# Decoder stack: gated FFNs, two attentions, mLSTM, gated linear recurrence, final norm

A Trainium2 kernel in Tile, and a series of changes to it. Each change is traced through the code, then its result is given.

The kernel keeps the residual stream as eight `[128, 512]` tiles `h` and updates them in place through `ffn`, `mixer`, a second `ffn`, `mlstm` and `rglru`, then normalises, transposes and stores. Each fp32 operand of the weight products is split into a high and a low float32r part, and `mm3` sums three products in PSUM. The weights stream through `wload`, and results leave PSUM by VectorE or ScalarE, mostly into tiles of the tags `act` and `chain`. In `mixer`, the list `fill` holds projections, gates and branch products as closures, and `fills` pops them between the attention steps so that TensorE has work. Tile derives every semaphore from the tile accesses; a tile takes a slot at its first write and returns it after its last reader.

## The inputs

The reference program's inputs, by name, type and shape:

~~~text
x: float32 [1, 512, 1024]
ffn1_norm: float32 [1, 1024]
ffn1_w_gate: float32 [1, 1024, 2816]
ffn1_w_up: float32 [1, 1024, 2816]
ffn1_w_down: float32 [1, 2816, 1024]
mix_norm: float32 [1, 1024]
w_in: float32 [1, 1024, 4352]
na_rpb: float32 [1, 8, 15, 31]
sink_logit: float32 [1, 8]
w_branch_a: float32 [1, 512, 1024]
w_branch_b: float32 [1, 512, 1024]
w_out: float32 [1, 1024, 1024]
ffn2_norm: float32 [1, 1024]
ffn2_w_gate: float32 [1, 1024, 2816]
ffn2_w_up: float32 [1, 1024, 2816]
ffn2_w_down: float32 [1, 2816, 1024]
final_norm: float32 [1024]
ln_g_2: float32 [2, 1024]
final_g_2: float32 [1024]
m_w_in_2: float32 [1, 1024, 6152]
m_conv_w_2: float32 [1, 4, 2048]
m_conv_b_2: float32 [1, 2048]
m_w_q_2: float32 [1, 4, 512, 256]
m_w_k_2: float32 [1, 4, 512, 256]
m_w_v_2: float32 [1, 4, 512, 512]
m_b_i_2: float32 [1, 4]
m_b_f_2: float32 [1, 4]
m_norm_w_2: float32 [1, 2048]
m_skip_2: float32 [1, 2048]
m_w_out_2: float32 [1, 2048, 1024]
r_w_in_2: float32 [1, 1024, 3072]
r_conv_w_2: float32 [1, 4, 1536]
r_conv_b_2: float32 [1, 1536]
r_w_a_2: float32 [1, 8, 192, 192]
r_b_a_2: float32 [1, 1536]
r_w_x_2: float32 [1, 8, 192, 192]
r_b_x_2: float32 [1, 1536]
r_lam_2: float32 [1, 1536]
r_w_out_2: float32 [1, 1536, 1024]
~~~

## The kernel

This version passes the check below.

~~~python
from contextlib import ExitStack
import concourse.bass as bass
import concourse.tile as tile
from concourse import mybir
from concourse.masks import make_identity
from concourse._compat import with_exitstack
F32 = mybir.dt.float32
F32R = mybir.dt.float32r
AF = mybir.ActivationFunctionType
ALU = mybir.AluOpType
PSUM = bass.MemoryType.PSUM
P = 128
T = 512
D = 1024
KD = D // P
FF = 2816
KF = FF // P
EPS = 1e-6
NEG = -1e30
BIG = 3e38
WU = 1024
BOOST = 75
EVAC = 100
VEC = {}
_n = 0
for _name, _w in (
    ("g1", 8), ("gm", 8), ("g2", 8), ("gf", 8), ("l0", 8), ("l1", 8), ("fin", 8),
    ("mcw", 64), ("mcb", 16), ("mnw", 16), ("msk", 16),
    ("rcw", 48), ("rcb", 12), ("rba", 12), ("rbx", 12), ("lam", 12),
    ("sink", 8), ("bi", 1), ("bf", 1),
):
    VEC[_name] = (_n, _w)
    _n += _w
NVEC = _n
PAD = 478
@with_exitstack
def kernel_body(ctx: ExitStack, tc: tile.TileContext, a, out):
    nc = tc.nc
    V, S, G, PE = nc.vector, nc.scalar, nc.gpsimd, nc.tensor
    cp = ctx.enter_context(tc.tile_pool(name="cp", bufs=1))
    op = ctx.enter_context(tc.tile_pool(name="op", bufs=1))
    ap = ctx.enter_context(tc.tile_pool(name="ap", bufs=40))
    wp = ctx.enter_context(tc.tile_pool(name="wp", bufs=5))
    sp = ctx.enter_context(tc.tile_pool(name="sp", bufs=32))
    hp = ctx.enter_context(tc.tile_pool(name="hp", bufs=KD))
    rp = ctx.enter_context(tc.tile_pool(name="rp", bufs=2))
    xp = ctx.enter_context(tc.tile_pool(name="xp", bufs=18))
    vp = ctx.enter_context(tc.tile_pool(name="vp", bufs=5))
    pp = ctx.enter_context(tc.tile_pool(name="pp", bufs=4, space=PSUM))
    qp = ctx.enter_context(tc.tile_pool(name="qp", bufs=4, space=PSUM))
    def act_tile(dt=F32):
        return ap.tile([P, T], dt, tag="act", name="act")
    def bank():
        return pp.tile([P, T], F32, tag="bank", name="bank")
    def ctile(dt=F32):
        return xp.tile([P, T], dt, tag="chain", name="chain")
    def cbank():
        return qp.tile([P, T], F32, tag="cbank", name="cbank")
    def small(n):
        return sp.tile([P, 16], F32, tag="small", name="small")[:, :n]
    def f(t):
        return t.bitcast(F32)
    vec = cp.tile([P, NVEC + PAD], F32, tag="vec", name="vec")
    S.dma_start(vec[:, :NVEC], a["vec"])
    def vc(name, i=0, n=None):
        o, w = VEC[name]
        return vec[:, o + i : o + i + (1 if n is None else n)]
    ident = cp.tile([P, P], F32, tag="ident", name="ident")
    make_identity(nc, ident)
    ones = op.tile([P, T], F32, tag="ones", name="ones")
    V.memset(ones, 1.0)
    warm = cp.tile([P, 1], F32, tag="warm", name="warm")
    S.activation(warm, ones[:, :1], AF.Tanh)
    mhalf = cp.tile([P, 16], F32, tag="mhalf", name="mhalf")
    G.memset(mhalf, -0.5)
    def wload(src, cols=WU):
        with tc.high_priority(offset=BOOST):
            raw = wp.tile([P, WU], F32, tag="raw", name="raw", bufs=3)
            nc.sync.dma_start(raw[:, :cols], src)
            hi = wp.tile([P, WU], F32R, tag="hi", name="hi")
            S.copy(hi[:, :cols], raw[:, :cols])
            lo = wp.tile([P, WU], F32R, tag="lo", name="lo")
            V.tensor_tensor(lo[:, :cols], raw[:, :cols], f(hi[:, :cols]), op=ALU.subtract)
        return hi, lo
    with tc.high_priority(offset=1000):
        first = [wload(a["gu1"][0])]
    h = []
    for k in range(KD):
        t = hp.tile([P, T], F32, tag="h", name="h")
        with tc.high_priority(offset=1000):
            nc.sync.dma_start(t, a["xT"][k * P : (k + 1) * P, :])
        h.append(t)
    def mm3(ps, st, mv, start, stop):
        PE.matmul(ps, st[0], mv[0], start=start, stop=False)
        PE.matmul(ps, st[0], mv[1], start=False, stop=False)
        PE.matmul(ps, st[1], mv[0], start=False, stop=stop)
    def cut(pair, sl):
        return pair[0][:, sl], pair[1][:, sl]
    def split(x, mk=act_tile):
        hi = mk(F32R)
        S.copy(hi, x)
        lo = mk(F32R)
        V.tensor_tensor(lo, x, f(hi), op=ALU.subtract)
        return hi, lo
    def rowcol(t):
        return t.rearrange("p (r c) -> p r c", c=64)
    def colrow(t):
        return t.rearrange("p (c r) -> p r c", r=8)
    def operand(x, gain, perm=False):
        xs = []
        for k in range(KD):
            hi, lo = act_tile(F32R), act_tile(F32R)
            xi, hv, lv = (rowcol(x[k]), colrow(hi), colrow(lo)) if perm else (x[k], hi, lo)
            with tc.high_priority(offset=200):
                S.activation(hv, xi, AF.Copy, scale=gain[:, k : k + 1])
                V.scalar_tensor_tensor(lv, xi, gain[:, k : k + 1], f(hv), op0=ALU.mult, op1=ALU.subtract)
            xs.append((hi, lo))
        return xs
    def group(w, xs, ps=None, start=True, stop=True, base=0):
        if ps is None:
            ps = bank()
        n = len(xs)
        for k in range(n):
            c = (base + k) * P
            mm3(ps, cut(w, slice(c, c + P)), xs[k], start and k == 0, stop and k == n - 1)
        return ps
    def sumsq(x, perm=False, gain=None, fuse=False):
        acc = None
        for k in range(KD):
            sq = ctile()
            S.activation(sq, x[k], AF.Square, scale=1.0 if gain is None else gain[:, k : k + 1])
            if k == KD - 1:
                if fuse:
                    break
                t = ctile() if perm else sq
                v = (colrow(t), rowcol(sq), rowcol(acc)) if perm else (t, sq, acc)
                V.tensor_tensor(*v, op=ALU.add)
                sq = t
            elif k:
                V.tensor_tensor(sq, sq, acc, op=ALU.add)
            acc = sq
        ps = cbank()
        for b in range(4):
            c = slice(b * P, (b + 1) * P)
            PE.matmul(ps[:, b : b + 1], acc[:, c], ones[:, :1], start=True, stop=not fuse)
            if fuse:
                PE.matmul(ps[:, b : b + 1], sq[:, c], ones[:, :1], start=False, stop=True)
        return ps[:, :4]
    def rstd(ms):
        rs = small(4)
        V.tensor_scalar(rs, ms, 1.0 / D, EPS, op0=ALU.mult, op1=ALU.add)
        G.tensor_tensor(rs, rs, mhalf[:, :4], op=ALU.pow)
        return rs
    def rows(rs):
        ps = cbank()
        for b in range(4):
            PE.transpose(ps[:, b * P : (b + 1) * P], rs[:, b : b + 1].to_broadcast([P, P]), ident)
        rb = rp.tile([P, T], F32, tag="rb", name="rb")
        V.tensor_copy(rb, ps)
        return rb
    def stats(x, perm=False):
        rs = rstd(sumsq(x, perm))
        return rs, rows(rs)
    def silu2(ps, rb):
        g = act_tile()
        with tc.high_priority(offset=EVAC):
            V.tensor_tensor(g, ps, rb, op=ALU.mult)
        th = act_tile()
        S.activation(th, g, AF.Tanh, scale=0.5)
        s = act_tile()
        V.scalar_tensor_tensor(s, th, 1.0, g, op0=ALU.add, op1=ALU.mult)
        return s
    def ffn(x, gain, gu, dn, pre=None):
        xs = operand(x, gain)
        pre = pre or [wload(gu[0])]
        pre = [group(pre[n] if n < len(pre) else wload(gu[n]), xs, (bank if n < 2 else cbank)()) for n in range(4)]
        _, rb = stats(x)
        for k0 in range(0, KF, 8):
            k1 = min(KF, k0 + 8)
            pr = []
            for j in range(k0, k1):
                pg, pu = pre[2 * j : 2 * j + 2] if j < 2 else [group(wload(gu[2 * j + i]), xs) for i in range(2)]
                s = silu2(pg, rb)
                u = act_tile()
                with tc.high_priority(offset=EVAC):
                    V.tensor_tensor(u, pu, rb, op=ALU.mult)
                V.tensor_tensor(u, u, s, op=ALU.mult)
                pr.append(split(u))
            for o in range(KD):
                w = wload(dn[o][:, k0 * P : k1 * P], (k1 - k0) * P)
                ps = group(w, pr)
                with tc.high_priority(offset=EVAC):
                    V.scalar_tensor_tensor(x[o], ps, 0.25, x[o], op0=ALU.mult, op1=ALU.add)
    ffn(h, vc("g1", 0, 8), a["gu1"], a["dn1"], first)
    def mixer(x):
        xs = operand(x, vc("gm", 0, 8), perm=True)
        win = a["win"]
        pre = [group(wload(win[4 * (n % 2) + n // 2]), xs, (bank if n < 2 else cbank)()) for n in range(4)]
        rs, rb = stats(x, perm=True)
        def q_group(i):
            ps = pre[2 * i] if i < 2 else group(wload(win[i]), xs)
            t = act_tile()
            with tc.high_priority(offset=EVAC):
                V.scalar_tensor_tensor(t, ps, 0.125, rb, op0=ALU.mult, op1=ALU.mult)
            return t
        def k_group(i):
            ps = pre[2 * i + 1] if i < 2 else group(wload(win[4 + i]), xs)
            t = act_tile()
            with tc.high_priority(offset=EVAC):
                V.tensor_tensor(t, ps, rb, op=ALU.mult)
            return t
        def v_groups():
            vps = [bank() for _ in range(4)]
            for kk in range(4):
                w = wload(win[8 + kk])
                for b in range(4):
                    for j in range(2):
                        k = 2 * kk + j
                        mm3(vps[b], cut(xs[k], slice(b * P, b * P + P)), cut(w, slice(j * T, (j + 1) * T)),
                            k == 0, k == KD - 1)
            for b in range(4):
                t = vp.tile([P, T + 32], F32, tag="v", name="v")
                with tc.high_priority(offset=EVAC):
                    S.activation(t[:, :T], vps[b], AF.Copy, scale=rs[:, b : b + 1])
                va.append(t)
        rope_t = {}
        def rope_tables():
            for i in range(2):
                t = act_tile()
                S.dma_start(t, a["rope"][i])
                rope_t[i] = t
        def rope(ps, scale):
            t = act_tile()
            with tc.high_priority(offset=EVAC):
                V.scalar_tensor_tensor(rowcol(t), colrow(ps), scale, colrow(rb), op0=ALU.mult, op1=ALU.mult)
            r = act_tile()
            for q in range(4):
                s = q ^ 1
                nc.sync.dma_start(r[32 * q : 32 * q + 32, :], t[32 * s : 32 * s + 32, :])
            V.tensor_tensor(t, t, rope_t[0], op=ALU.mult)
            V.tensor_tensor(r, r, rope_t[1], op=ALU.mult)
            V.tensor_tensor(t, t, r, op=ALU.add)
            return t
        def kb_group():
            rope_tables()
            bk.append(rope(group(wload(win[16]), xs), 1.0))
        def qb_group(i):
            bq.append(rope(group(wload(win[12 + i]), xs), 0.125))
        def vb_group():
            ps = group(wload(win[17]), xs)
            t = act_tile()
            with tc.high_priority(offset=EVAC):
                V.tensor_tensor(rowcol(t), colrow(ps), colrow(rb), op=ALU.mult)
            pv = bank()
            for b in range(4):
                PE.transpose(pv[:, b * P : (b + 1) * P], t[:, b * P : (b + 1) * P], ident)
            vb = act_tile()
            S.copy(vb, pv)
            bv.append(vb)
        def gate(i):
            ps = group(wload(win[i]), xs)
            g = act_tile()
            with tc.high_priority(offset=EVAC):
                V.tensor_tensor(g, ps, rb, op=ALU.mult)
            S.activation(g, g, AF.Tanh, scale=0.5)
            return g
        def branch(br, o2, gts, y):
            w = wload(br[o2])
            for j in range(2):
                ps = group(w, y, base=4 * j)
                g = gts[2 * o2 + j]
                with tc.high_priority(offset=EVAC):
                    V.scalar_tensor_tensor(g, g, 1.0, ps, op0=ALU.add, op1=ALU.mult)
        def softmax(ps, n, e, bt, nm, sm, i, init):
            sx = ctile()
            V.tensor_tensor_reduce(sx[:, :n], ps, bt, scale=-1.0, scalar=init, op0=ALU.add, op1=ALU.min,
                                   accum_out=nm[:, i : i + 1])
            S.activation(e, sx[:, :n], AF.Exp, bias=nm[:, i : i + 1], scale=-1.0, accum_out=sm[:, i : i + 1])
        qc, kc, va, bk, bq, bv, ga, gb, ya, yb = ([] for _ in range(10))
        bias = {}
        def bias_tile(i):
            if i not in bias:
                bias[i] = ctile()
                S.dma_start(bias[i], a["bias"][i])
        def na_scores(i, hf):
            bias_tile(i)
            if hf:
                bias_tile(4 + i // 2)
            wid = (256, 256) if hf == 0 else (256, 128)
            pss = [cbank() for _ in range(2)]
            ros = [slice(64 * e, 64 * e + 64) for e in range(2)]
            for j in range(2):
                b = 2 * hf + j
                for e, ro in enumerate(ros):
                    pj = pss[e][:, 256 * j : 256 * j + wid[j]]
                    if b < 3:
                        PE.matmul(pj, qc[i][ro, 64 + 128 * b : 192 + 128 * b], kc[i][ro, 128 * b : 128 * b + 256],
                                  start=True, stop=True)
                    else:
                        PE.matmul(pj[0:64], qc[i][ro, 0:64], kc[i][ro, 0:128], start=True, stop=True)
                        PE.matmul(pj[64:128], qc[i][ro, 448:512], kc[i][ro, 384:512], start=True, stop=True)
            pms = []
            for e, ps in enumerate(pss):
                nm, sm, rc = small(2), small(2), small(2)
                pm = ctile()
                for j in range(2):
                    if 2 * hf + j < 3:
                        bt = bias[i][:, e * 256 : e * 256 + 256]
                    else:
                        bt = bias[4 + i // 2][:, (2 * (i % 2) + e) * 128 : (2 * (i % 2) + e) * 128 + 128]
                    c = slice(256 * j, 256 * j + wid[j])
                    softmax(ps[:, c], wid[j], pm[:, c], bt, nm, sm, j, BIG)
                V.reciprocal(rc, sm)
                for j in range(2):
                    c = slice(256 * j, 256 * j + wid[j])
                    V.tensor_scalar(pm[:, c], pm[:, c], rc[:, j : j + 1], None, op0=ALU.mult)
                pms.append(pm)
            return pms, sum(wid)
        def na_values(i, hf, po, pms, tot):
            ptcs = []
            for e, pm in enumerate(pms):
                pt = (cbank, bank)[e]()
                for c in range(0, tot, P):
                    PE.transpose(pt[:, c : c + P], pm[:, c : c + P], ident)
                ptc = ctile()
                S.copy(ptc[:, :tot], pt[:, :tot])
                ptcs.append(ptc)
            for j in range(2):
                b = 2 * hf + j
                for kb in range(2):
                    for e, ptc in enumerate(ptcs):
                        ro = slice(64 * e, 64 * e + 64)
                        hd = slice((2 * i + e) * 64, (2 * i + e) * 64 + 64)
                        if b < 3:
                            c = 256 * j + kb * P
                            PE.matmul(po[ro, 64 + 128 * b : 192 + 128 * b], va[b + kb][:, hd], ptc[:, c : c + P],
                                      start=kb == 0, stop=kb == 1)
                        elif kb == 0:
                            PE.matmul(po[ro, 0:64], va[0][:, hd], ptc[:, 256:320], start=True, stop=True)
                        else:
                            PE.matmul(po[ro, 448:512], va[3][:, hd], ptc[:, 320:384], start=True, stop=True)
        mask, nsink = [], []
        def gqa_consts():
            m = ctile()
            G.memset(m[:, :384], 0.0)
            G.affine_select(m[:, 0:128], m[:, 0:128], pattern=[[1, 128]], compare_op=ALU.is_ge, fill=NEG,
                            base=0, channel_multiplier=-1)
            G.affine_select(m[:, 256:384], m[:, 256:384], pattern=[[-1, 128]], compare_op=ALU.is_ge, fill=NEG,
                            base=0, channel_multiplier=1)
            mask.append(m)
            t = cp.tile([P, 8], F32, tag="nsink", name="nsink")
            V.tensor_scalar(t, vc("sink", 0, 8), -1.0, None, op0=ALU.mult)
            nsink.append(t)
        def gqa_scores(nb, fills):
            b0, b1 = max(0, nb - 1), min(4, nb + 2)
            n = (b1 - b0) * P
            mo = (b0 - nb + 1) * P
            ros = [slice(64 * g, 64 * g + 64) for g in range(2)]
            nms, sms = ([small(4) for _ in range(2)] for _ in range(2))
            es = ([], [])
            for i in range(4):
                pss = [cbank() for _ in range(2)]
                for ps, ro in zip(pss, ros):
                    PE.matmul(ps[:, :n], bq[i][ro, nb * P : nb * P + P], bk[0][ro, b0 * P : b1 * P],
                              start=True, stop=True)
                for g, ps in enumerate(pss):
                    e = ctile()
                    softmax(ps[:, :n], n, e[:, :n], mask[0][:, mo : mo + n], nms[g], sms[g], i,
                            nsink[0][:, 4 * g + i : 4 * g + i + 1])
                    es[g].append(e)
                if i == 1:
                    fills(1)
            for g in range(2):
                rc = small(4)
                V.tensor_tensor(rc, nms[g], vc("sink", 4 * g, 4), op=ALU.add)
                S.activation(rc, rc, AF.Exp)
                V.tensor_tensor(rc, rc, sms[g], op=ALU.add)
                V.reciprocal(rc, rc)
                for i in range(4):
                    V.tensor_scalar(es[g][i][:, :n], es[g][i][:, :n], rc[:, i : i + 1], None, op0=ALU.mult)
            return es
        def gqa_values(nb, po, es):
            b0, b1 = max(0, nb - 1), min(4, nb + 2)
            for kb in range(b0, b1):
                ptcs = []
                for g in range(2):
                    pt = (cbank, bank)[g]()
                    for i in range(4):
                        c = (kb - b0) * P
                        PE.transpose(pt[:, i * P : (i + 1) * P], es[g][i][:, c : c + P], ident)
                    ptc = ctile()
                    S.copy(ptc, pt)
                    ptcs.append(ptc)
                for g, ptc in enumerate(ptcs):
                    PE.matmul(po[64 * g : 64 * g + 64, :], bv[0][:, kb * P + 64 * g : kb * P + 64 * g + 64], ptc,
                              start=kb == b0, stop=kb == b1 - 1)
        def gqa_out(nb, po):
            if not yb:
                yb.extend((act_tile(F32R), act_tile(F32R)) for _ in range(4))
            for i in range(4):
                hv, lv = (colrow(z)[:, 2 * nb : 2 * nb + 2, :] for z in yb[i])
                pi = rowcol(po)[:, 2 * i : 2 * i + 2, :]
                S.copy(hv, pi)
                V.tensor_tensor(lv, pi, f(hv), op=ALU.subtract)
        def add_gate(lst, i):
            lst.append(gate(i))
        for i in range(2):
            qc.append(q_group(i))
            kc.append(k_group(i))
        v_groups()
        fill = []
        for i in range(2, 4):
            fill += [lambda i=i: qc.append(q_group(i)), lambda i=i: kc.append(k_group(i))]
        fill += [kb_group] + [lambda i=i: qb_group(i) for i in range(4)] + [vb_group]
        fill += [lambda o=o: add_gate(ga, 18 + o) for o in range(8)]
        fill += [lambda o=o: branch(a["wba"], o, ga, ya) for o in range(4)]
        fill += [lambda o=o: add_gate(gb, 26 + o) for o in range(4)]
        fill.reverse()
        def fills(n=1):
            for _ in range(n):
                if fill:
                    fill.pop()()
        its = [(i, hf) for i in range(4) for hf in range(2)]
        sc = na_scores(*its[0])
        for n, it in enumerate(its):
            fills()
            nxt = na_scores(*its[n + 1]) if n + 1 < len(its) else None
            fills()
            if n % 2 == 0:
                po = cbank()
            na_values(*it, po, *sc)
            if n % 2 == 1:
                ya.append(split(po, ctile))
            sc = nxt
        gqa_consts()
        sc = gqa_scores(0, fills)
        for nb in range(4):
            fills()
            nxt = gqa_scores(nb + 1, fills) if nb < 3 else None
            fills()
            po = cbank()
            gqa_values(nb, po, sc)
            gqa_out(nb, po)
            sc = nxt
        fills(len(fill))
        for o in range(4, KD):
            add_gate(gb, 26 + o)
        for o in range(4):
            branch(a["wbb"], o, gb, yb)
        mg = []
        for o in range(KD):
            V.tensor_tensor(ga[o], ga[o], gb[o], op=ALU.add)
            mg.append(split(ga[o]))
        for o in range(KD):
            ps = group(wload(a["wout"][o]), mg)
            with tc.high_priority(offset=EVAC):
                V.scalar_tensor_tensor(rowcol(x[o]), colrow(ps), 0.5, rowcol(x[o]), op0=ALU.mult, op1=ALU.add)
    mixer(h)
    ffn(h, vc("g2", 0, 8), a["gu2"], a["dn2"])
    def mlstm(x):
        g0 = small(8)
        V.tensor_tensor(g0, vc("gf", 0, 8), vc("l0", 0, 8), op=ALU.mult)
        xs = operand(x, g0)
        psf = group(wload(a["mif"]), xs, cbank())
        pre = [group(wload(a["mh"][0][j]), xs) for j in range(2)]
        s1 = sumsq(x)
        s2 = sumsq(x, gain=vc("gf", 0, 8))
        rs1 = rstd(s1)
        ms = small(4)
        V.tensor_tensor(ms, rs1, rs1, op=ALU.mult)
        V.tensor_tensor(ms, ms, s2, op=ALU.mult)
        rs = rstd(ms)
        V.tensor_tensor(rs, rs, rs1, op=ALU.mult)
        rsh = small(4)
        V.tensor_scalar(rsh, rs, 0.5, None, op0=ALU.mult)
        rb = rows(rs)
        nwh = cp.tile([P, 16], F32, tag="nwh", name="nwh")
        V.tensor_scalar(nwh, vc("mnw", 0, 16), 0.5, None, op0=ALU.mult)
        skq = cp.tile([P, 16], F32, tag="skq", name="skq")
        V.tensor_scalar(skq, vc("msk", 0, 16), 0.25, None, op0=ALU.mult)
        R = slice(0, 4)
        gT, em, cT = (cp.tile([P, 16], F32, tag=n, name=n) for n in ("gT", "em", "cT"))
        def row():
            return ctile()[R, :]
        def gate_rows():
            it, ft = row(), row()
            V.tensor_tensor(it, psf[0:4, :], rb[0:4, :], op=ALU.mult)
            V.tensor_scalar(it, it, vc("bi")[R], None, op0=ALU.add)
            V.tensor_tensor(ft, psf[32:36, :], rb[32:36, :], op=ALU.mult)
            V.tensor_scalar(ft, ft, vc("bf")[R], None, op0=ALU.add)
            ps = cbank()
            for b in range(4):
                PE.transpose(ps[:, 4 * b : 4 * b + 4], ft[:, b * P : (b + 1) * P], ident[R, R])
            fT, t = small(16), small(16)
            V.tensor_copy(fT, ps[:, :16])
            V.scalar_tensor_tensor(t, fT, -1.0, fT, op0=ALU.mult, op1=ALU.max)
            S.activation(t, t, AF.Exp, scale=-1.0)
            l = log1p(t, lambda: small(16))
            V.scalar_tensor_tensor(fT, fT, 0.0, l, op0=ALU.min, op1=ALU.subtract)
            ps = cbank()
            for b in range(4):
                PE.transpose(ps[R, b * P : (b + 1) * P], fT[:, 4 * b : 4 * b + 4], ident)
            ct, gt, cm = row(), row(), row()
            V.tensor_tensor_scan(ct, ones[R, :], ps[R, :], 0.0, op0=ALU.mult, op1=ALU.add)
            V.tensor_tensor(gt, it, ct, op=ALU.subtract)
            V.tensor_tensor_scan(cm, ones[R, :], gt, 0.0, op0=ALU.mult, op1=ALU.max)
            V.tensor_tensor(ct, ct, cm, op=ALU.add)
            ps = cbank()
            for i, t in enumerate((gt, ct, cm)):
                for b in range(4):
                    c = 16 * i + 4 * b
                    PE.transpose(ps[:, c : c + 4], t[:, b * P : (b + 1) * P], ident[R, R])
            V.tensor_copy(gT, ps[:, 0:16])
            S.activation(em, ps[:, 16:32], AF.Exp, scale=-1.0)
            V.tensor_copy(cT, ps[:, 32:48])
        def residual():
            rb1 = rows(rs1)
            for k in range(KD):
                V.scalar_tensor_tensor(x[k], x[k], vc("gf", k), rb1, op0=ALU.mult, op1=ALU.mult)
        st = [dict() for _ in range(4)]
        def z_proj(hd):
            st[hd]["z2"] = [silu2(group(wload(a["mh"][hd][4 + j]), xs), rb) for j in range(4)]
        def x_proj(hd):
            xm, xr = [], []
            for j in range(4):
                ps = pre.pop(0) if pre else group(wload(a["mh"][hd][j]), xs)
                t = act_tile()
                with tc.high_priority(offset=EVAC):
                    V.tensor_tensor(t, ps, rb, op=ALU.mult)
                xm.append(split(t))
                xr.append(t)
            st[hd].update(xm=xm, xr=xr)
        def x_conv(hd):
            xc2, xcs = [], []
            for j, t in enumerate(st[hd].pop("xr")):
                c = conv(t, "mcw", 16, "mcb", 4 * hd + j)
                th = act_tile()
                S.activation(th, c, AF.Tanh, scale=0.5)
                V.scalar_tensor_tensor(c, th, 1.0, c, op0=ALU.add, op1=ALU.mult)
                xc2.append(c)
                xcs.append(split(c))
            st[hd].update(xc2=xc2, xcs=xcs)
        def v_proj(hd):
            xm = st[hd].pop("xm")
            vps = [bank() for _ in range(4)]
            for kk in range(2):
                w = wload(a["mh"][hd][14 + kk])
                for b in range(4):
                    for j in range(2):
                        k = 2 * kk + j
                        mm3(vps[b], cut(xm[k], slice(b * P, b * P + P)), cut(w, slice(j * T, (j + 1) * T)),
                            k == 0, k == 3)
            vt = []
            for b in range(4):
                hi = vp.tile([P, T + 32], F32R, tag="v", name="v")
                lo = act_tile(F32R)
                with tc.high_priority(offset=EVAC):
                    S.copy(hi[:, :T], vps[b])
                    V.tensor_tensor(lo, vps[b], f(hi[:, :T]), op=ALU.subtract)
                G.memset(hi[:, T : T + 2].bitcast(F32), 1.0)
                vt.append((hi, lo))
            st[hd]["v"] = vt
        def qk_proj(hd):
            xcs = st[hd].pop("xcs")
            qk = []
            for i in range(2):
                w = wload(a["mh"][hd][12 + i])
                w3 = tuple(z.rearrange("p (k m) -> p k m", k=4) for z in w)
                for m in range(2):
                    ps = bank()
                    for k in range(4):
                        mm3(ps, tuple(z[:, k, m * P : (m + 1) * P] for z in w3), xcs[k], k == 0, k == 3)
                    t = act_tile()
                    with tc.high_priority(offset=EVAC):
                        S.activation(t, ps, AF.Copy, scale=(1.0 / 32, 0.5)[i])
                    qk.append(t)
            st[hd]["qk"] = qk
        def o_proj(hd):
            ops = [bank() for _ in range(4)]
            for kk in range(4):
                w = wload(a["mh"][hd][8 + kk])
                for b in range(4):
                    for j in range(2):
                        k = 2 * kk + j
                        mm3(ops[b], cut(xs[k], slice(b * P, b * P + P)), cut(w, slice(j * T, (j + 1) * T)),
                            k == 0, k == KD - 1)
            ot = []
            for b in range(4):
                t = ctile()
                with tc.high_priority(offset=EVAC):
                    S.activation(t, ops[b], AF.Tanh, scale=rsh[:, b : b + 1])
                ot.append(t)
            st[hd]["o"] = ot
        def scores(hd):
            qk = st[hd].pop("qk")
            ps = cbank()
            for b in range(4):
                c = 4 * b + hd
                PE.transpose(ps[:, b * P : (b + 1) * P], cT[:, c : c + 1].to_broadcast([P, P]), ident)
            cb = ctile()
            V.tensor_copy(cb, ps)
            sm = []
            for s in range(4):
                n = T - s * P
                ps = cbank()
                for k in range(2):
                    PE.matmul(ps[:, :n], qk[2 + k][:, s * P : s * P + P], qk[k][:, s * P :], start=k == 0, stop=k == 1)
                e = ctile()
                V.tensor_scalar(e[:, :n], cb[:, s * P :], gT[:, 4 * s + hd : 4 * s + hd + 1], 0.0,
                                op0=ALU.subtract, op1=ALU.max)
                S.activation(e[:, :n], e[:, :n], AF.Exp, scale=-1.0)
                G.affine_select(e[:, :P], e[:, :P], pattern=[[1, P]], compare_op=ALU.is_ge, fill=0.0,
                                base=0, channel_multiplier=-1)
                V.tensor_tensor(e[:, :n], ps[:, :n], e[:, :n], op=ALU.mult)
                hi, lo = act_tile(F32R), act_tile(F32R)
                S.copy(hi[:, :n], e[:, :n])
                V.tensor_tensor(lo[:, :n], e[:, :n], f(hi[:, :n]), op=ALU.subtract)
                sm.append((hi, lo))
            st[hd]["sm"] = sm
        def numer(hd):
            sm, vt, qp = st[hd].pop("sm"), st[hd].pop("v"), st[hd]["o"]
            s1, s2, dn, ss = small(4), small(4), small(4), small(4)
            for b in range(4):
                pa, pb = cbank(), cbank()
                for s in range(b + 1):
                    wh, wl = cut(sm[s], slice((b - s) * P, (b - s) * P + P))
                    vh, vl = vt[s]
                    for ps, c0, c1, n in ((pa, 0, 256, 256), (pb, 256, 514, 258)):
                        PE.matmul(ps[:, :n], wh, vh[:, c0:c1], start=s == 0, stop=False)
                        PE.matmul(ps[:, :256], wh, vl[:, c0 : c0 + 256], start=False, stop=False)
                        PE.matmul(ps[:, :n], wl, vh[:, c0:c1], start=False, stop=s == b)
                V.tensor_copy(dn[:, b : b + 1], pb[:, 256:257])
                t = qp[b]
                V.scalar_tensor_tensor(t[:, :256], t[:, :256], 1.0, pa[:, :256], op0=ALU.add, op1=ALU.mult,
                                       accum_out=s1[:, b : b + 1])
                V.scalar_tensor_tensor(t[:, 256:], t[:, 256:], 1.0, pb[:, :256], op0=ALU.add, op1=ALU.mult,
                                       accum_out=s2[:, b : b + 1])
            V.tensor_tensor(s1, s1, s2, op=ALU.add)
            V.tensor_scalar(s1, s1, -1.0 / T, None, op0=ALU.mult)
            for b in range(4):
                t = ctile()
                S.activation(t, qp[b], AF.Square, bias=s1[:, b : b + 1], accum_out=ss[:, b : b + 1])
            w_ = small(4)
            V.scalar_tensor_tensor(dn, dn, -1.0, dn, op0=ALU.mult, op1=ALU.max)
            V.tensor_tensor(dn, dn, em.rearrange("p (b h) -> p h b", h=4)[:, hd, :], op=ALU.max)
            V.reciprocal(w_, dn)
            V.tensor_scalar(w_, w_, 0.5, None, op0=ALU.mult)
            V.tensor_tensor(ss, ss, w_, op=ALU.mult)
            V.tensor_tensor(ss, ss, w_, op=ALU.mult)
            V.tensor_scalar(ss, ss, 1.0 / T, EPS, op0=ALU.mult, op1=ALU.add)
            G.tensor_tensor(ss, ss, mhalf[:, :4], op=ALU.pow)
            V.tensor_tensor(w_, w_, ss, op=ALU.mult)
            for b in range(4):
                V.tensor_scalar(qp[b], qp[b], s1[:, b : b + 1], w_[:, b : b + 1], op0=ALU.add, op1=ALU.mult)
        def y_out(hd):
            qp, xc2, z2 = st[hd].pop("o"), st[hd].pop("xc2"), st[hd].pop("z2")
            ys = []
            for j in range(4):
                ps = cbank()
                for b in range(4):
                    PE.transpose(ps[:, b * P : (b + 1) * P], qp[b][:, j * P : (j + 1) * P], ident)
                i = 4 * hd + j
                S.activation(xc2[j], xc2[j], AF.Copy, scale=skq[:, i : i + 1])
                V.scalar_tensor_tensor(xc2[j], ps, nwh[:, i : i + 1], xc2[j], op0=ALU.mult, op1=ALU.add)
                V.tensor_tensor(xc2[j], xc2[j], z2[j], op=ALU.mult)
                ys.append(split(xc2[j], ctile))
            st[hd]["y"] = ys
        def out_proj(hd, o0=0, o1=4):
            ys = st[hd]["y"]
            for o2 in range(o0, o1):
                w = wload(a["mo"][hd][o2])
                for j in range(2):
                    ps = group(w, ys, base=4 * j)
                    o = 2 * o2 + j
                    with tc.high_priority(offset=EVAC):
                        V.tensor_tensor(x[o], ps, x[o], op=ALU.add)
        x_proj(0)
        z_proj(0)
        gate_rows()
        x_conv(0)
        o_proj(0)
        residual()
        qk_proj(0)
        for hd in range(3):
            scores(hd)
            (o_proj if hd else v_proj)(hd)
            numer(hd)
            z_proj(hd + 1)
            y_out(hd)
            x_proj(hd + 1)
            v_proj(hd + 1)
            x_conv(hd + 1)
            if hd < 2:
                out_proj(hd)
            else:
                o_proj(3)
            qk_proj(hd + 1)
        scores(3)
        out_proj(2, 0, 1)
        numer(3)
        out_proj(2, 1, 3)
        y_out(3)
        out_proj(2, 3, 4)
        out_proj(3)
    def log1p(y, mk):
        z = mk()
        V.tensor_scalar(z, y, 2.0, None, op0=ALU.add)
        V.reciprocal(z, z)
        V.tensor_tensor(z, z, y, op=ALU.mult)
        z2 = mk()
        V.tensor_tensor(z2, z, z, op=ALU.mult)
        p = mk()
        V.tensor_scalar(p, z2, 1.0 / 19, None, op0=ALU.mult)
        for d in range(17, 1, -2):
            V.scalar_tensor_tensor(p, p, 1.0 / d, z2, op0=ALU.add, op1=ALU.mult)
        V.scalar_tensor_tensor(p, p, 1.0, z, op0=ALU.add, op1=ALU.mult)
        V.tensor_scalar(p, p, 2.0, None, op0=ALU.mult)
        return p
    def conv(t, w, nt, b, i):
        c = act_tile()
        V.tensor_scalar(c, t, vc(w, 3 * nt + i), vc(b, i), op0=ALU.mult, op1=ALU.add)
        for j in range(2, -1, -1):
            s = 3 - j
            V.scalar_tensor_tensor(c[:, s:], t[:, : T - s], vc(w, j * nt + i), c[:, s:], op0=ALU.mult, op1=ALU.add)
        return c
    mlstm(h)
    def rglru(x):
        xs = operand(x, vc("l1", 0, 8))
        pre = [group(wload(a["rxr"][j]), xs, (bank if j < 2 else cbank)()) for j in range(3)]
        _, rb = stats(x)
        bah, bxh = small(12), small(12)
        V.tensor_scalar(bah, vc("rba", 0, 12), 0.5, None, op0=ALU.mult)
        V.tensor_scalar(bxh, vc("rbx", 0, 12), 0.5, None, op0=ALU.mult)
        lam = vc("lam", 0, 12)
        t = small(12)
        V.scalar_tensor_tensor(t, lam, -1.0, lam, op0=ALU.mult, op1=ALU.max)
        S.activation(t, t, AF.Exp, scale=-1.0)
        l = log1p(t, lambda: small(12))
        spl = small(12)
        V.tensor_scalar(spl, lam, -1.0, 0.0, op0=ALU.mult, op1=ALU.max)
        V.tensor_tensor(spl, spl, l, op=ALU.add)
        sp4, sp2 = small(12), small(12)
        V.tensor_scalar(sp4, spl, -4.0, None, op0=ALU.mult)
        V.tensor_scalar(sp2, spl, 2.0, None, op0=ALU.mult)
        blocks = ((0, 0), (1, 0), (0, 1), (1, 1), (2, 1), (1, 2), (2, 2))
        st = [dict() for _ in range(4)]
        def x_proj(p):
            xc, xcs = [], []
            for j in range(3):
                i = 3 * p + j
                ps = pre.pop(0) if pre else group(wload(a["rxr"][i]), xs)
                t = act_tile()
                with tc.high_priority(offset=EVAC):
                    V.tensor_tensor(t, ps, rb, op=ALU.mult)
                c = conv(t, "rcw", 12, "rcb", i)
                xc.append(c)
                xcs.append(split(c))
            st[p].update(xc=xc, xcs=xcs)
        def g_proj(p):
            st[p]["z2"] = [silu2(group(wload(a["rg"][3 * p + j]), xs), rb) for j in range(3)]
        def gates(p):
            xcs = st[p].pop("xcs")
            out_ = []
            for gi in range(2):
                w = wload(a["rgate"][p][gi], 7 * P)
                ths = []
                for m in range(3):
                    ps = cbank()
                    bl = [n for n in range(7) if blocks[n][1] == m]
                    for n in bl:
                        mm3(ps, cut(w, slice(n * P, n * P + P)), xcs[blocks[n][0]], n == bl[0], n == bl[-1])
                    th = ctile()
                    i = 3 * p + m
                    S.activation(th, ps, AF.Tanh, bias=(bah, bxh)[gi][:, i : i + 1], scale=0.5)
                    ths.append(th)
                out_.append(ths)
            st[p]["gates"] = out_
        def recur(p):
            (tr, ti), xc, z2 = st[p].pop("gates"), st[p].pop("xc"), st[p].pop("z2")
            avs = []
            for j in range(3):
                i = 3 * p + j
                av = ctile()
                S.activation(av, tr[j], AF.Exp, bias=sp4[:, i : i + 1], scale=sp4[:, i : i + 1])
                S.activation(tr[j], tr[j], AF.Tanh, bias=sp2[:, i : i + 1], scale=sp2[:, i : i + 1])
                avs.append(av)
            for j in range(3):
                S.activation(tr[j], tr[j], AF.Sqrt)
            ys = []
            for j in range(3):
                u, hs = ti[j], tr[j]
                V.scalar_tensor_tensor(u, u, 1.0, xc[j], op0=ALU.add, op1=ALU.mult)
                V.scalar_tensor_tensor(hs, avs[j], 1.0, hs, op0=ALU.add, op1=ALU.mult)
                V.tensor_tensor(u, u, hs, op=ALU.mult)
                V.tensor_tensor_scan(hs, avs[j], u, 0.0, op0=ALU.mult, op1=ALU.add)
                V.tensor_tensor(hs, hs, z2[j], op=ALU.mult)
                ys.append(split(hs))
            return ys
        def out_proj(hf, ys, o0=0, o1=KD):
            for o in range(o0, o1):
                ps = group(wload(a["ro"][hf][o], 6 * P), ys)
                with tc.high_priority(offset=EVAC):
                    V.scalar_tensor_tensor(x[o], ps, 0.25, x[o], op0=ALU.mult, op1=ALU.add)
        x_proj(0)
        g_proj(0)
        x_proj(1)
        gates(0)
        g_proj(1)
        y0 = recur(0)
        x_proj(2)
        gates(1)
        g_proj(2)
        y0 += recur(1)
        x_proj(3)
        gates(2)
        out_proj(0, y0, 0, 4)
        y1 = recur(2)
        g_proj(3)
        gates(3)
        y1 += recur(3)
        out_proj(0, y0, 4, 8)
        out_proj(1, y1)
    rglru(h)
    hg = []
    for k in range(KD):
        t = act_tile()
        V.tensor_scalar(t, h[k], vc("fin", k), None, op0=ALU.mult)
        hg.append(t)
    ms = sumsq(h, fuse=True)
    half = []
    for q in range(2):
        for b in range(4):
            ps = (cbank, bank)[q]()
            for k in range(4):
                PE.transpose(ps[:, k * P : (k + 1) * P], hg[4 * q + k][:, b * P : (b + 1) * P], ident)
            half.append(ps)
    rs = rstd(ms)
    for b in range(4):
        for q in range(2):
            t = act_tile()
            if q == 0:
                S.activation(t, half[b], AF.Copy, scale=rs[:, b : b + 1])
            else:
                V.tensor_scalar(t, half[4 + b], rs[:, b : b + 1], None, op0=ALU.mult)
            (nc.sync, S)[q].dma_start(out[b * P : (b + 1) * P, q * T : (q + 1) * T], t)
def layouts(inputs):
    import numpy as np
    i = {k: np.asarray(v) for k, v in inputs.items()}
    def kt(w):
        k, m = w.shape
        return np.ascontiguousarray(w.reshape(k // P, P, m).transpose(1, 0, 2)).reshape(P, -1)
    def cols(w):
        return [kt(w[:, c : c + P]) for c in range(0, w.shape[1], P)]
    def kpairs(w):
        return [kt(w[k : k + 2 * P]) for k in range(0, w.shape[0], 2 * P)]
    a = {"xT": np.ascontiguousarray(i["x"][0].T)}
    for n in ("1", "2"):
        g, u = cols(i[f"ffn{n}_w_gate"][0]), cols(i[f"ffn{n}_w_up"][0])
        a["gu" + n] = np.stack([w for p in zip(g, u) for w in p])
        a["dn" + n] = np.stack(cols(i[f"ffn{n}_w_down"][0]))
    w = i["w_in"][0]
    perm = np.concatenate([np.r_[64 * h : 64 * h + 64, 256 + 64 * h : 256 + 64 * h + 64] for h in range(4)])
    a["win"] = np.stack(
        cols(w[:, 0:512]) + cols(w[:, 512:1024]) + kpairs(w[:, 1024:1536])
        + cols(w[:, 1536:2048][:, perm]) + cols(w[:, 2048:2304]) + cols(w[:, 2304:]))
    def two(w):
        c = cols(w)
        return np.stack([np.concatenate(c[j : j + 2], axis=1) for j in range(0, 8, 2)])
    a["wba"] = two(i["w_branch_a"][0])
    a["wbb"] = two(i["w_branch_b"][0][perm])
    a["wout"] = np.stack(cols(i["w_out"][0]))
    rpb = i["na_rpb"][0]
    r = np.arange(8)
    ro = r[None, :] - r[:, None] + 7
    c, y = np.arange(16), np.arange(32)
    co = y[None, :] - c[:, None] + 7
    ok = (y[None, :] >= c[:, None]) & (y[None, :] <= c[:, None] + 15)
    b = rpb[:, ro[None, :, None, :], np.where(ok, co, 0)[:, None, :, None]]
    b = np.where(ok[None, :, None, :, None], b, np.float32(NEG)).reshape(8, P, 256)
    b1 = b.reshape(4, 2, P, 256).transpose(0, 2, 1, 3).reshape(4, P, 512)
    ce, ye = np.r_[0:8, 56:64], np.arange(16)
    co = (np.where(ce < 8, 0, 48)[:, None] + ye[None, :]) - ce[:, None] + 15
    e = rpb[:, ro[None, :, None, :], co[:, None, :, None]].reshape(8, P, P)
    b2 = e.reshape(2, 4, P, P).transpose(0, 2, 1, 3).reshape(2, P, 512)
    a["bias"] = np.concatenate([b1, b2])
    half = 32
    inv = np.float32(10000.0) ** (-np.arange(half, dtype=np.float32) / np.float32(half))
    ang = np.arange(T, dtype=np.float32)[:, None] * inv[None, :].astype(np.float32)
    cos, sin = np.cos(ang).T, np.sin(ang).T
    a["rope"] = np.stack([np.concatenate([cos] * 4), np.concatenate([-sin, sin, -sin, sin])]).astype(np.float32)
    mw = i["m_w_in_2"][0]
    mif = np.zeros((D, P), np.float32)
    mif[:, 0:4] = mw[:, 6144:6148]
    mif[:, 32:36] = mw[:, 6148:6152]
    a["mif"] = kt(mif)
    a["mh"] = np.stack([
        np.stack(
            cols(mw[:, 512 * h : 512 * h + 512]) + cols(mw[:, 2048 + 512 * h : 2560 + 512 * h])
            + kpairs(mw[:, 4096 + 512 * h : 4608 + 512 * h])
            + [kt(i["m_w_q_2"][0, h]), kt(i["m_w_k_2"][0, h])] + kpairs(i["m_w_v_2"][0, h]))
        for h in range(4)])
    mo = i["m_w_out_2"][0]
    a["mo"] = np.stack([two(mo[512 * h : 512 * h + 512]) for h in range(4)])
    rw = i["r_w_in_2"][0]
    a["rxr"] = np.stack(cols(rw[:, :1536]))
    a["rg"] = np.stack(cols(rw[:, 1536:]))
    blocks = ((0, 0), (1, 0), (0, 1), (1, 1), (2, 1), (1, 2), (2, 2))
    gt = []
    for p in range(4):
        for n in ("r_w_a_2", "r_w_x_2"):
            m = np.zeros((384, 384), np.float32)
            m[:192, :192] = i[n][0, 2 * p]
            m[192:, 192:] = i[n][0, 2 * p + 1]
            gt.append(np.concatenate([m[k * P : (k + 1) * P, c * P : (c + 1) * P] for k, c in blocks], axis=1))
    a["rgate"] = np.stack(gt).reshape(4, 2, P, 7 * P)
    rwo = i["r_w_out_2"][0]
    a["ro"] = np.stack([np.stack(cols(rwo[:768])), np.stack(cols(rwo[768:]))])
    def pv(v):
        return v.reshape(-1, P).T
    def head4(v):
        o = np.zeros((P, 1), np.float32)
        o[:4, 0] = v
        return o
    parts = {
        "g1": pv(i["ffn1_norm"][0]), "gm": pv(i["mix_norm"][0]), "g2": pv(i["ffn2_norm"][0]),
        "gf": pv(i["final_norm"]), "l0": pv(i["ln_g_2"][0]), "l1": pv(i["ln_g_2"][1]), "fin": pv(i["final_g_2"]),
        "mcw": np.concatenate([pv(i["m_conv_w_2"][0, j]) for j in range(4)], axis=1),
        "mcb": pv(i["m_conv_b_2"][0]), "mnw": pv(i["m_norm_w_2"][0]), "msk": pv(i["m_skip_2"][0]),
        "rcw": np.concatenate([pv(i["r_conv_w_2"][0, j]) for j in range(4)], axis=1),
        "rcb": pv(i["r_conv_b_2"][0]), "rba": pv(i["r_b_a_2"][0]), "rbx": pv(i["r_b_x_2"][0]),
        "lam": pv(i["r_lam_2"][0]), "sink": np.tile(i["sink_logit"][0][None, :], (P, 1)),
        "bi": head4(i["m_b_i_2"][0]), "bf": head4(i["m_b_f_2"][0]),
    }
    a["vec"] = np.concatenate([parts[n] for n in VEC], axis=1)
    return {k: np.ascontiguousarray(v) for k, v in a.items()}
def kernel(**inputs):
    import numpy as np
    import concourse.bacc as bacc
    from concourse.bass_utils import run_bass_kernel_spmd
    nc = bacc.Bacc("TRN2", target_bir_lowering=False, num_devices=1)
    lay = layouts(inputs)
    arrays = {f"in_{k}_dram": v for k, v in lay.items()}
    args = {
        k: nc.dram_tensor(f"in_{k}_dram", v.shape, mybir.dt.from_np(v.dtype), kind="ExternalInput").ap()
        for k, v in lay.items()
    }
    out = nc.dram_tensor("out_0_dram", (T, D), F32, kind="ExternalOutput").ap()
    with tile.TileContext(nc) as tc:
        kernel_body(tc, args, out)
    r = run_bass_kernel_spmd(nc, [arrays], core_ids=[0])
    got = r.results[0]["out_0_dram"]
    return got[None]
~~~

## The check

Each version is built for the chip and then run in the instruction-level simulator with its race detector on. The run must end, and the outputs must be finite and agree with the reference within bounds. A version can fail by a data race (a PSUM bank conflict among them), a semaphore race, a deadlock, NaN or inf, wrong values, a read of memory that it has not written, or a refusal by the build. The simulator fills memory that was never written with NaN and refuses most reads of bytes that still belong to an earlier tile. Tile gives a tile its slot at its first write; tiles of one tag take their slots in the order in which the code first writes them, while other ready work may be reordered; a deadlock over slots is found when the kernel is built.

## Change 1, to the kernel above

~~~diff
--- before.py
+++ after.py
@@ -282,63 +282,54 @@
             if i not in bias:
                 bias[i] = ctile()
                 S.dma_start(bias[i], a["bias"][i])
-        def na_scores(i, hf):
+        def na_scores(i, hf, e):
             bias_tile(i)
             if hf:
                 bias_tile(4 + i // 2)
+            ro = slice(64 * e, 64 * e + 64)
             wid = (256, 256) if hf == 0 else (256, 128)
-            pss = [cbank() for _ in range(2)]
-            ros = [slice(64 * e, 64 * e + 64) for e in range(2)]
+            ps = cbank()
             for j in range(2):
                 b = 2 * hf + j
-                for e, ro in enumerate(ros):
-                    pj = pss[e][:, 256 * j : 256 * j + wid[j]]
-                    if b < 3:
-                        PE.matmul(pj, qc[i][ro, 64 + 128 * b : 192 + 128 * b], kc[i][ro, 128 * b : 128 * b + 256],
-                                  start=True, stop=True)
-                    else:
-                        PE.matmul(pj[0:64], qc[i][ro, 0:64], kc[i][ro, 0:128], start=True, stop=True)
-                        PE.matmul(pj[64:128], qc[i][ro, 448:512], kc[i][ro, 384:512], start=True, stop=True)
-            pms = []
-            for e, ps in enumerate(pss):
-                nm, sm, rc = small(2), small(2), small(2)
-                pm = ctile()
-                for j in range(2):
-                    if 2 * hf + j < 3:
-                        bt = bias[i][:, e * 256 : e * 256 + 256]
-                    else:
-                        bt = bias[4 + i // 2][:, (2 * (i % 2) + e) * 128 : (2 * (i % 2) + e) * 128 + 128]
-                    c = slice(256 * j, 256 * j + wid[j])
-                    softmax(ps[:, c], wid[j], pm[:, c], bt, nm, sm, j, BIG)
-                V.reciprocal(rc, sm)
-                for j in range(2):
-                    c = slice(256 * j, 256 * j + wid[j])
-                    V.tensor_scalar(pm[:, c], pm[:, c], rc[:, j : j + 1], None, op0=ALU.mult)
-                pms.append(pm)
-            return pms, sum(wid)
-        def na_values(i, hf, po, pms, tot):
-            ptcs = []
-            for e, pm in enumerate(pms):
-                pt = (cbank, bank)[e]()
-                for c in range(0, tot, P):
-                    PE.transpose(pt[:, c : c + P], pm[:, c : c + P], ident)
-                ptc = ctile()
-                S.copy(ptc[:, :tot], pt[:, :tot])
-                ptcs.append(ptc)
+                pj = ps[:, 256 * j : 256 * j + wid[j]]
+                if b < 3:
+                    PE.matmul(pj, qc[i][ro, 64 + 128 * b : 192 + 128 * b], kc[i][ro, 128 * b : 128 * b + 256],
+                              start=True, stop=True)
+                else:
+                    PE.matmul(pj[0:64], qc[i][ro, 0:64], kc[i][ro, 0:128], start=True, stop=True)
+                    PE.matmul(pj[64:128], qc[i][ro, 448:512], kc[i][ro, 384:512], start=True, stop=True)
+            nm, sm, rc = small(2), small(2), small(2)
+            pm = ctile()
+            for j in range(2):
+                if 2 * hf + j < 3:
+                    bt = bias[i][:, e * 256 : e * 256 + 256]
+                else:
+                    bt = bias[4 + i // 2][:, (2 * (i % 2) + e) * 128 : (2 * (i % 2) + e) * 128 + 128]
+                c = slice(256 * j, 256 * j + wid[j])
+                softmax(ps[:, c], wid[j], pm[:, c], bt, nm, sm, j, BIG)
+            V.reciprocal(rc, sm)
+            for j in range(2):
+                c = slice(256 * j, 256 * j + wid[j])
+                V.tensor_scalar(pm[:, c], pm[:, c], rc[:, j : j + 1], None, op0=ALU.mult)
+            return pm, sum(wid)
+        def na_values(i, hf, e, po, pm, tot):
+            ro = slice(64 * e, 64 * e + 64)
+            hd = slice((2 * i + e) * 64, (2 * i + e) * 64 + 64)
+            pt = cbank()
+            for c in range(0, tot, P):
+                PE.transpose(pt[:, c : c + P], pm[:, c : c + P], ident)
+            ptc = ctile()
+            S.copy(ptc[:, :tot], pt[:, :tot])
             for j in range(2):
                 b = 2 * hf + j
-                for kb in range(2):
-                    for e, ptc in enumerate(ptcs):
-                        ro = slice(64 * e, 64 * e + 64)
-                        hd = slice((2 * i + e) * 64, (2 * i + e) * 64 + 64)
-                        if b < 3:
-                            c = 256 * j + kb * P
-                            PE.matmul(po[ro, 64 + 128 * b : 192 + 128 * b], va[b + kb][:, hd], ptc[:, c : c + P],
-                                      start=kb == 0, stop=kb == 1)
-                        elif kb == 0:
-                            PE.matmul(po[ro, 0:64], va[0][:, hd], ptc[:, 256:320], start=True, stop=True)
-                        else:
-                            PE.matmul(po[ro, 448:512], va[3][:, hd], ptc[:, 320:384], start=True, stop=True)
+                if b < 3:
+                    for kb in range(2):
+                        c = 256 * j + kb * P
+                        PE.matmul(po[ro, 64 + 128 * b : 192 + 128 * b], va[b + kb][:, hd], ptc[:, c : c + P],
+                                  start=kb == 0, stop=kb == 1)
+                else:
+                    PE.matmul(po[ro, 0:64], va[0][:, hd], ptc[:, 256:320], start=True, stop=True)
+                    PE.matmul(po[ro, 448:512], va[3][:, hd], ptc[:, 320:384], start=True, stop=True)
         mask, nsink = [], []
         def gqa_consts():
             m = ctile()
@@ -420,16 +411,15 @@
             for _ in range(n):
                 if fill:
                     fill.pop()()
-        its = [(i, hf) for i in range(4) for hf in range(2)]
+        its = [(i, hf, e) for i in range(4) for hf in range(2) for e in range(2)]
         sc = na_scores(*its[0])
         for n, it in enumerate(its):
             fills()
             nxt = na_scores(*its[n + 1]) if n + 1 < len(its) else None
-            fills()
-            if n % 2 == 0:
+            if n % 4 == 0:
                 po = cbank()
             na_values(*it, po, *sc)
-            if n % 2 == 1:
+            if n % 4 == 3:
                 ya.append(split(po, ctile))
             sc = nxt
         gqa_consts()
~~~

The change makes `na_scores` and `na_values` handle one head `e` per call, over sixteen iterations with one `fills()` each and `po` kept for four. Two things are to be checked: whether the four `cbank` slots suffice while `po` stays live across four iterations, and whether `fills()` has appended `qc[i]` and `kc[i]` before `na_scores` reads them.

`cbank` tiles come from `qp` with `bufs=4`. Each `na_scores` call takes one, last read by its own `softmax` calls; each `na_values` call takes one as `pt`, last read by `S.copy(ptc[:, :tot], pt[:, :tot])`. In PSUM the fills write only `bank` tiles. `po` lives from `if n % 4 == 0:` to `ya.append(split(po, ctile))`, so in code order at most two `cbank` tiles are live and each request meets a free slot. The four iterations on one `po` share one `i`: `hf` 0 writes columns 64 to 319, `hf` 1 the rest, and `e` picks 64 partitions. Each `kb` pair is adjacent, so no group on the same partitions starts inside an open one, and `po` is whole at the split.

`qc` and `kc` hold entries 0 and 1 before the loop. `fill` begins with `q_group(2)`, `k_group(2)`, `q_group(3)`, `k_group(3)`, popped at `n` = 0 to 3. `i` = 2 first appears in `its[8]`, scored at `n` = 7, and `i` = 3 in `its[12]`, scored at `n` = 11. Each entry is in its list before it is indexed.

Verdict: it passes the check.

Result: the version passed the check.

## Change 2, on top of change 1

~~~diff
--- before.py
+++ after.py
@@ -342,49 +342,40 @@
             t = cp.tile([P, 8], F32, tag="nsink", name="nsink")
             V.tensor_scalar(t, vc("sink", 0, 8), -1.0, None, op0=ALU.mult)
             nsink.append(t)
-        def gqa_scores(nb, fills):
+        def gqa_scores(nb, g):
             b0, b1 = max(0, nb - 1), min(4, nb + 2)
             n = (b1 - b0) * P
             mo = (b0 - nb + 1) * P
-            ros = [slice(64 * g, 64 * g + 64) for g in range(2)]
-            nms, sms = ([small(4) for _ in range(2)] for _ in range(2))
-            es = ([], [])
+            ro = slice(64 * g, 64 * g + 64)
+            nm, sm = small(4), small(4)
+            es = []
             for i in range(4):
-                pss = [cbank() for _ in range(2)]
-                for ps, ro in zip(pss, ros):
-                    PE.matmul(ps[:, :n], bq[i][ro, nb * P : nb * P + P], bk[0][ro, b0 * P : b1 * P],
-                              start=True, stop=True)
-                for g, ps in enumerate(pss):
-                    e = ctile()
-                    softmax(ps[:, :n], n, e[:, :n], mask[0][:, mo : mo + n], nms[g], sms[g], i,
-                            nsink[0][:, 4 * g + i : 4 * g + i + 1])
-                    es[g].append(e)
-                if i == 1:
-                    fills(1)
-            for g in range(2):
-                rc = small(4)
-                V.tensor_tensor(rc, nms[g], vc("sink", 4 * g, 4), op=ALU.add)
-                S.activation(rc, rc, AF.Exp)
-                V.tensor_tensor(rc, rc, sms[g], op=ALU.add)
-                V.reciprocal(rc, rc)
+                ps = cbank()
+                PE.matmul(ps[:, :n], bq[i][ro, nb * P : nb * P + P], bk[0][ro, b0 * P : b1 * P], start=True, stop=True)
+                e = ctile()
+                softmax(ps[:, :n], n, e[:, :n], mask[0][:, mo : mo + n], nm, sm, i,
+                        nsink[0][:, 4 * g + i : 4 * g + i + 1])
+                es.append(e)
+            rc = small(4)
+            V.tensor_tensor(rc, nm, vc("sink", 4 * g, 4), op=ALU.add)
+            S.activation(rc, rc, AF.Exp)
+            V.tensor_tensor(rc, rc, sm, op=ALU.add)
+            V.reciprocal(rc, rc)
+            for i in range(4):
+                V.tensor_scalar(es[i][:, :n], es[i][:, :n], rc[:, i : i + 1], None, op0=ALU.mult)
+            return es
+        def gqa_values(nb, g, po, es):
+            b0, b1 = max(0, nb - 1), min(4, nb + 2)
+            ro = slice(64 * g, 64 * g + 64)
+            for kb in range(b0, b1):
+                pt = cbank()
                 for i in range(4):
-                    V.tensor_scalar(es[g][i][:, :n], es[g][i][:, :n], rc[:, i : i + 1], None, op0=ALU.mult)
-            return es
-        def gqa_values(nb, po, es):
-            b0, b1 = max(0, nb - 1), min(4, nb + 2)
-            for kb in range(b0, b1):
-                ptcs = []
-                for g in range(2):
-                    pt = (cbank, bank)[g]()
-                    for i in range(4):
-                        c = (kb - b0) * P
-                        PE.transpose(pt[:, i * P : (i + 1) * P], es[g][i][:, c : c + P], ident)
-                    ptc = ctile()
-                    S.copy(ptc, pt)
-                    ptcs.append(ptc)
-                for g, ptc in enumerate(ptcs):
-                    PE.matmul(po[64 * g : 64 * g + 64, :], bv[0][:, kb * P + 64 * g : kb * P + 64 * g + 64], ptc,
-                              start=kb == b0, stop=kb == b1 - 1)
+                    c = (kb - b0) * P
+                    PE.transpose(pt[:, i * P : (i + 1) * P], es[i][:, c : c + P], ident)
+                ptc = ctile()
+                S.copy(ptc, pt)
+                PE.matmul(po[ro, :], bv[0][:, kb * P + 64 * g : kb * P + 64 * g + 64], ptc,
+                          start=kb == b0, stop=kb == b1 - 1)
         def gqa_out(nb, po):
             if not yb:
                 yb.extend((act_tile(F32R), act_tile(F32R)) for _ in range(4))
@@ -423,14 +414,16 @@
                 ya.append(split(po, ctile))
             sc = nxt
         gqa_consts()
-        sc = gqa_scores(0, fills)
-        for nb in range(4):
-            fills()
-            nxt = gqa_scores(nb + 1, fills) if nb < 3 else None
-            fills()
-            po = cbank()
-            gqa_values(nb, po, sc)
-            gqa_out(nb, po)
+        its = [(nb, g) for nb in range(4) for g in range(2)]
+        sc = gqa_scores(*its[0])
+        for n, it in enumerate(its):
+            fills(1 + n % 2)
+            nxt = gqa_scores(*its[n + 1]) if n + 1 < len(its) else None
+            if n % 2 == 0:
+                po = cbank()
+            gqa_values(*it, po, sc)
+            if n % 2 == 1:
+                gqa_out(it[0], po)
             sc = nxt
         fills(len(fill))
         for o in range(4, KD):
~~~

The change makes `gqa_scores` and `gqa_values` handle one group `g` per call and moves all fills into the outer loop. Two things are to be checked: whether every `act` tile the fills write can get a slot while `bq` stays live until its last `gqa_scores`, and whether both halves of `po` are complete and intact when `gqa_out` reads them.

Sixteen entries leave `fill` in the neighbourhood loop, up to `ga[5]`. `fills(1 + n % 2)` then pops `ga[6]` and `ga[7]` at `n` = 0 and 1, the four `branch` calls by `n` = 3, `gb[0]` at 4, `gb[1]` and `gb[2]` at 5, and `gb[3]` at 6. From the first `gqa_out`, `act` holds `xs` 16, `ga` 8, `yb` 8, `bq` 4, `bk` 1 and `bv` 1, which is 38, so `gb[0]` and `gb[1]` make 40. `gb[2]` and `gb[3]` wait in two of four `bank` slots. The last reader of `bq` and `bk` is `gqa_scores(3, 1)`, called at `n` = 6, which takes only `cbank`, `chain` and `small` tiles. It runs and returns five slots, and all gates fit.

`po` is taken at even `n`. Group 0 accumulates over its `kb` range into partitions 0 to 63, group 1 at odd `n` into 64 to 127. The Trainium skill's page "PSUM — Partial Sum Buffer" limits a start to the quadrants written, so neither half disturbs the other. `gqa_out(it[0], po)` follows the second half.

Verdict: it passes the check.

Result: the version passed the check.

## Change 3, to the kernel above

~~~diff
--- before.py
+++ after.py
@@ -39,7 +39,7 @@
     V, S, G, PE = nc.vector, nc.scalar, nc.gpsimd, nc.tensor
     cp = ctx.enter_context(tc.tile_pool(name="cp", bufs=1))
     op = ctx.enter_context(tc.tile_pool(name="op", bufs=1))
-    ap = ctx.enter_context(tc.tile_pool(name="ap", bufs=40))
+    ap = ctx.enter_context(tc.tile_pool(name="ap", bufs=38))
     wp = ctx.enter_context(tc.tile_pool(name="wp", bufs=5))
     sp = ctx.enter_context(tc.tile_pool(name="sp", bufs=32))
     hp = ctx.enter_context(tc.tile_pool(name="hp", bufs=KD))
~~~

The change lowers `bufs` of the pool `ap`, which holds every `act` tile, from 40 to 38. Two things are to be checked: whether the gates `gb` can all get slots beside `xs`, `ga` and `yb` at the end of `mixer`, and whether `x_conv(0)` can get slots for its `split` tiles beside `xs`, `xm`, `z2` and `xc2`.

A gate takes its `act` slot at `V.tensor_tensor(g, ps, rb, op=ALU.mult)`, after its group has filled a `bank`. Once `gqa_out` has written `yb`, the tag holds `xs` 16, `ga` 8, `yb` 8, `bq` 4, `bk` 1 and `bv` 1: 38. `gb[0]` and `gb[1]` wait in two of four banks. Apart from the gate `gb[2]`, which its `fills(1)` pops into a third bank, `gqa_scores` with `nb` = 3 takes only `cbank`, `chain` and `small` tiles, so it runs and returns the five slots of `bq` and `bk`. After the loop, 32 plus `gb[0]` to `gb[5]` make 38. `gb[6]` waits in a bank while the group of `gb[7]`, last reader of `xs`, fills another; sixteen slots then return.

Before `x_conv(0)` stand `xs` 16, `xm` 8, `z2` 4 and `xr` 4: 32. Each `j` swaps `t` for `c` and adds two in `split(c)`, so 38 are held after `j` = 2. Once `o_proj(0)` has emptied the banks, the four groups of `qk_proj(0)` own one each and read `xcs[0]` to `xcs[2]` before `xcs[3]`. Those matmuls are ready work; they return six slots, and the last `c`, `th` and `split` fit. `qk_proj(1)`, `qk_proj(2)`, `scores(0)` and `rglru` overrun 38 in code order too; there the last group of `qk_proj`, `v_proj(0)`, `gates`, `recur` and the groups of `g_proj(3)` are ready readers that return slots in the same way.

Verdict: it passes the check.

Result: the version passed the check.

## Change 4, to the kernel above

~~~diff
--- before.py
+++ after.py
@@ -425,11 +425,10 @@
         for n, it in enumerate(its):
             fills()
             nxt = na_scores(*its[n + 1]) if n + 1 < len(its) else None
-            fills()
-            if n % 2 == 0:
+            if n % 4 == 0:
                 po = cbank()
             na_values(*it, po, *sc)
-            if n % 2 == 1:
+            if n % 4 == 3:
                 ya.append(split(po, ctile))
             sc = nxt
         gqa_consts()
~~~

The change drops the second `fills()` from the neighbourhood-attention loop, allocates `po` every fourth iteration and splits it into `ya` every fourth. Two things are to be checked: whether `bk`, `bq` and `bv` are filled before `gqa_scores` and `gqa_values` index them, and whether each `i` has its `po` result split into `ya` before another `i` writes the same columns.

`fill` begins with two `q_group` and two `k_group` entries, then `kb_group`, four `qb_group` entries and `vb_group`. Eight iterations with one `fills()` each pop through `qb_group(2)`, so `bk` is filled. `gqa_scores(0, fills)` pops `qb_group(3)` under `if i == 1:`, ahead of its read of `bq[3]`. The first `fills()` for `nb` = 0 pops `vb_group` ahead of `gqa_values`. Every entry is appended before it is indexed.

`its` runs `hf` fastest, so `n` = 0 and 1 are `i` = 0, and `n` = 2 and 3 are `i` = 1, all on the `po` taken at `n` = 0. One `i` covers all 512 columns: `hf` 0 writes 64 to 319, `hf` 1 the rest. Nothing reads `po` between `n` = 1 and `n` = 2. At `n` = 2 and 3 the matmuls with `start` true overwrite those columns, and the heads of `i` = 0 are lost; `i` = 3 likewise replaces `i` = 2. `ya` gets two entries, for `i` = 1 and 3. In `branch`, `group` takes `n = len(xs)` as 2, so these meet weight blocks 0 and 1, and blocks 2 and 3 go unused. The branch sum is finite and wrong.

Verdict: it gives wrong values.

Result: the version gave wrong values.

~~~text
output 0 (1, 512, 1024): relative error 1.156e+00 (under 2e-2 is asked for); farthest at (0, 205, 663): -2.8494114875793457 for 2.917424440383911
~~~
